# Attention value stage divided into a weights stage and a product stage, with the head loop rescheduled around them

A Trainium2 kernel in Tile, reviewed for correctness before it was run.

## The reference

~~~python
import math
import jax, jax.numpy as jnp
from jax import lax
import numpy as np
D_MODEL = 1024
BATCH = 1
SEQ = 1024
DEPTH = 1
N_M = 4
HD_M = 128
MW = N_M * HD_M
MLSTM_CHUNK = 128
CONV_W = 5
N_A = 4
HD_A = 64
AW = N_A * 2 * HD_A
D_MIX = MW + AW
Q_BLOCK = 128
REL_BUCKETS = 32
REL_MAX_DIST = 128
D_FF = 4 * D_MODEL
EPS = 1e-6
C_QK_M = 0
C_V_M = 2 * MW
C_O_M = 3 * MW
C_G = 4 * MW
C_Q_A = C_G + 4 * N_M
C_K_A = C_Q_A + AW
C_V_A = C_K_A + AW
D_IN = C_V_A + AW
kernel_name = 'hybrid_mlstm_diffattn_block'
def rms(x, g):
    xf = x.astype(jnp.float32)
    return xf * lax.rsqrt(jnp.mean(xf * xf, axis=-1, keepdims=True) + EPS) * g.astype(jnp.float32)
def t5_bucket(rel):
    nb = REL_BUCKETS // 2
    max_exact = nb // 2
    n = jnp.abs(rel)
    is_small = n < max_exact
    nf = jnp.maximum(n, 1).astype(jnp.float32)
    large = max_exact + (jnp.log(nf / max_exact) / math.log(REL_MAX_DIST / max_exact) * (nb - max_exact)).astype(jnp.int32)
    large = jnp.minimum(large, nb - 1)
    return jnp.where(rel > 0, nb, 0) + jnp.where(is_small, n, large)
def dwconv_centred(x, w, b):
    C = x.shape[-1]
    y = lax.conv_general_dilated(x, w[:, None, :].astype(x.dtype), window_strides=(1,), padding='SAME',
                                 dimension_numbers=('NWC', 'WIO', 'NWC'), feature_group_count=C)
    return y + b.astype(x.dtype)
def to_heads(t, H, d):
    B, S, _ = t.shape
    return t.reshape(B, S, H, d).transpose(0, 2, 1, 3)
def mlstm_chunkwise(q, k, v, log_i, log_f):
    B, H, S, d = q.shape
    L = MLSTM_CHUNK
    nc = S // L
    def chunks(t):
        return jnp.moveaxis(t.reshape(B, H, nc, L, *t.shape[3:]), 2, 0)
    tri = jnp.tril(jnp.ones((L, L), dtype=bool))
    def step(carry, inp):
        C, n, m = carry
        qc, kc, vc, ic, fc = inp
        b = jnp.cumsum(fc, axis=-1)
        D = jnp.where(tri, b[..., :, None] - b[..., None, :] + ic[..., None, :], -jnp.inf)
        inter = b + m[..., None]
        m_t = jnp.maximum(inter, jnp.max(D, axis=-1))
        scale = jnp.exp(inter - m_t)
        wqk = jnp.einsum('bhtd,bhsd->bhts', qc, kc) * jnp.exp(D - m_t[..., None])
        num = scale[..., None] * jnp.einsum('bhtk,bhkv->bhtv', qc, C) + jnp.einsum('bhts,bhsv->bhtv', wqk, vc)
        den = scale * jnp.einsum('bhtk,bhk->bht', qc, n) + jnp.sum(wqk, axis=-1)
        h = num / jnp.maximum(jnp.abs(den), jnp.exp(-m_t))[..., None]
        bL = b[..., -1]
        g = bL[..., None] - b + ic
        m_new = jnp.maximum(bL + m, jnp.max(g, axis=-1))
        decay = jnp.exp(bL + m - m_new)
        ws = jnp.exp(g - m_new[..., None])
        C_new = decay[..., None, None] * C + jnp.einsum('bhs,bhsk,bhsv->bhkv', ws, kc, vc)
        n_new = decay[..., None] * n + jnp.einsum('bhs,bhsk->bhk', ws, kc)
        return (C_new, n_new, m_new), h
    init = (jnp.zeros((B, H, d, d), jnp.float32), jnp.zeros((B, H, d), jnp.float32), jnp.zeros((B, H), jnp.float32))
    _, hs = lax.scan(step, init, (chunks(q), chunks(k), chunks(v), chunks(log_i), chunks(log_f)))
    return jnp.moveaxis(hs, 0, 2).reshape(B, H, S, d)
def mlstm_group(qk, v, o, gates, gate_b, norm_g):
    B, S, _ = v.shape
    q = to_heads(qk[..., :MW], N_M, HD_M).astype(jnp.float32)
    k = to_heads(qk[..., MW:], N_M, HD_M).astype(jnp.float32) * (HD_M ** -0.5)
    vh = to_heads(v, N_M, HD_M).astype(jnp.float32)
    g = gates.astype(jnp.float32).reshape(B, S, 4, N_M) + gate_b.astype(jnp.float32)
    g = g.transpose(2, 0, 3, 1)
    hf = mlstm_chunkwise(q, k, vh, g[0], jax.nn.log_sigmoid(g[1]))
    fl = lambda t: jnp.flip(t, axis=2)
    hb = fl(mlstm_chunkwise(fl(q), fl(k), fl(vh), fl(g[2]), fl(jax.nn.log_sigmoid(g[3]))))
    hs = rms(hf + hb, norm_g.reshape(N_M, 1, HD_M))
    hs = hs.transpose(0, 2, 1, 3).reshape(B, S, MW)
    return jax.nn.sigmoid(o.astype(jnp.float32)) * hs
def diff_attention_group(qa, ka, va, q_g, k_g, lam_vec, lam_init, rel_bias, sub_g):
    B, S, _ = qa.shape
    q = qa.reshape(B, S, N_A, 2, HD_A).transpose(0, 3, 2, 1, 4)
    k = ka.reshape(B, S, N_A, 2, HD_A).transpose(0, 3, 2, 1, 4)
    q = rms(q, q_g) * (HD_A ** -0.5)
    k = rms(k, k_g)
    vh = va.reshape(B, S, N_A, 2 * HD_A).transpose(0, 2, 1, 3).astype(jnp.float32)
    lv = lam_vec.astype(jnp.float32)
    lam = jnp.exp(jnp.sum(lv[0] * lv[1])) - jnp.exp(jnp.sum(lv[2] * lv[3])) + lam_init
    nq = S // Q_BLOCK
    qb = q.reshape(B, 2, N_A, nq, Q_BLOCK, HD_A).transpose(3, 0, 1, 2, 4, 5)
    starts = jnp.arange(nq, dtype=jnp.int32) * Q_BLOCK
    kpos = jnp.arange(S, dtype=jnp.int32)
    table = rel_bias.astype(jnp.float32)
    def block(args):
        qblk, start = args
        qpos = start + jnp.arange(Q_BLOCK, dtype=jnp.int32)
        bias = table[t5_bucket(kpos[None, :] - qpos[:, None])].transpose(2, 0, 1)
        logits = jnp.einsum('bmhqd,bmhkd->bmhqk', qblk, k) + bias
        p = jax.nn.softmax(logits, axis=-1)
        a = p[:, 0] - lam * p[:, 1]
        return jnp.einsum('bhqk,bhkv->bhqv', a, vh)
    out = lax.map(block, (qb, starts))
    out = out.transpose(1, 2, 0, 3, 4).reshape(B, N_A, S, 2 * HD_A)
    out = rms(out, sub_g.reshape(N_A, 1, 2 * HD_A)) * (1.0 - lam_init)
    return out.transpose(0, 2, 1, 3).reshape(B, S, AW)
def setup_inputs(seed: int = 0) -> dict:
    key = jax.random.key(seed)
    ks = jax.random.split(key, 20)
    f32 = jnp.float32
    nrm = lambda k, s, sc: jax.random.normal(k, s, f32) * sc
    forget_base = jnp.array([0.0, 1.0, 0.0, 1.0], f32)[:, None] * jnp.linspace(3.0, 6.0, N_M, dtype=f32)[None, :]
    return {
        'x': nrm(ks[0], (BATCH, SEQ, D_MODEL), 1.0),
        'norm1_g': 1.0 + nrm(ks[1], (DEPTH, D_MODEL), 0.02),
        'w_in': nrm(ks[2], (DEPTH, D_MODEL, D_IN), D_MODEL ** -0.5),
        'conv_w': nrm(ks[3], (DEPTH, CONV_W, 2 * MW), CONV_W ** -0.5),
        'conv_b': nrm(ks[4], (DEPTH, 2 * MW), 0.01),
        'gate_b': forget_base[None] + nrm(ks[5], (DEPTH, 4, N_M), 0.1),
        'mlstm_norm_g': 1.0 + nrm(ks[6], (DEPTH, MW), 0.02),
        'q_norm_g': 1.0 + nrm(ks[7], (DEPTH, HD_A), 0.02),
        'k_norm_g': 1.0 + nrm(ks[8], (DEPTH, HD_A), 0.02),
        'lambdas': nrm(ks[9], (DEPTH, 4, HD_A), 0.1),
        'diff_norm_g': 1.0 + nrm(ks[10], (DEPTH, AW), 0.02),
        'rel_bias': nrm(ks[11], (REL_BUCKETS, N_A), 0.5),
        'w_out': nrm(ks[12], (DEPTH, D_MIX, D_MODEL), D_MIX ** -0.5),
        'norm2_g': 1.0 + nrm(ks[13], (DEPTH, D_MODEL), 0.02),
        'w_ff1': nrm(ks[14], (DEPTH, D_MODEL, D_FF), D_MODEL ** -0.5),
        'w_ff2': nrm(ks[15], (DEPTH, D_FF, D_MODEL), D_FF ** -0.5),
    }
def reference(x, norm1_g, w_in, conv_w, conv_b, gate_b, mlstm_norm_g, q_norm_g, k_norm_g, lambdas,
              diff_norm_g, rel_bias, w_out, norm2_g, w_ff1, w_ff2):
    dt = x.dtype
    for l in range(DEPTH):
        lam_init = 0.8 - 0.6 * math.exp(-0.3 * l)
        h = rms(x, norm1_g[l]).astype(dt)
        p = h @ w_in[l]
        qk_m = jax.nn.silu(dwconv_centred(p[..., C_QK_M:C_V_M], conv_w[l], conv_b[l]))
        mix_a = mlstm_group(qk_m, p[..., C_V_M:C_O_M], p[..., C_O_M:C_G], p[..., C_G:C_Q_A],
                            gate_b[l], mlstm_norm_g[l])
        mix_b = diff_attention_group(p[..., C_Q_A:C_K_A], p[..., C_K_A:C_V_A], p[..., C_V_A:D_IN],
                                     q_norm_g[l], k_norm_g[l], lambdas[l], lam_init, rel_bias, diff_norm_g[l])
        mixed = jnp.concatenate([mix_a, mix_b], axis=-1).astype(dt)
        x = x + (mixed @ w_out[l]).astype(dt)
        u = rms(x, norm2_g[l]).astype(dt) @ w_ff1[l]
        u = jnp.square(jax.nn.relu(u))
        x = x + (u @ w_ff2[l]).astype(dt)
    return x
_drawn_inputs = setup_inputs
def setup_inputs(seed=0):
    import zlib
    import numpy as np
    out = dict(_drawn_inputs(seed))
    spreads = {}
    factors = {'conv_b': 8.0,
     'mlstm_norm_g': 7.942,
     'q_norm_g': 5.437,
     'k_norm_g': 5.831,
     'lambdas': 5.165,
     'diff_norm_g': 5.466,
     'norm2_g': 3.322}
    for name, (base, spread) in spreads.items():
        noise = np.random.default_rng([zlib.crc32(name.encode()), seed]).standard_normal(out[name].shape)
        drawn = base * np.exp(spread * noise) if base else spread * noise
        out[name] = __import__('jax').numpy.asarray(drawn.astype(out[name].dtype))
    for name, factor in factors.items():
        out[name] = (out[name] * factor).astype(out[name].dtype)
    return out
~~~

## The kernel before

This version passed the check below.

Parts that the change does not touch are left out, as marked.

~~~python
import math
from contextlib import ExitStack, nullcontext
import concourse.bass as bass
import concourse.tile as tile
from concourse import mybir
from concourse._compat import with_exitstack
from concourse.masks import make_identity
F32 = mybir.dt.float32
F32R = mybir.dt.float32r
AF = mybir.ActivationFunctionType
ALU = mybir.AluOpType
PSUM = bass.MemoryType.PSUM
P = 128
S = 1024
D = 1024
KT = D // P
NC = S // P
NH = 4
HB = 512
EPS = 1e-6
LAM_INIT = 0.8 - 0.6 * math.exp(-0.3 * 0)
BIG = 1e30
N_FF = 32
N_PAIR = N_FF // 2
N_FIRST = 6
NTOE = 1408
V_G1 = 0
V_CW = 8
V_CB = 48
V_MG = 56
V_DG = 60
V_G2 = 64
V_QG = 72
V_KG = 73
V_GI = 74
V_GF = 75
V_LM = 76
V_N = V_LM + 256
@with_exitstack
def hybrid_block_kernel(ctx: ExitStack, tc: tile.TileContext, xT, w_v, w_kg, w_c, w_va, w_qa, w_o, w_1, w_2, vec, rel, onehot, outT):
    nc = tc.nc
    const = ctx.enter_context(tc.tile_pool(reuse_waits="tile", name="const", bufs=1))
# ... lines 43 to 55 left out
    ident = const.tile([P, P], F32, name="ident")
    make_identity(nc, ident)
    ones = const.tile([P, P], F32, name="ones")
    nc.gpsimd.memset(ones, 1.0)
    vecs = const.tile([P, V_N], F32, name="vecs")
# ... lines 61 to 63 left out
    cst = const.tile([P, 32], F32, name="cst")
# ... lines 65 to 67 left out
    mhalf = const.tile([P, 16], F32, name="mhalf")
# ... lines 69 to 85 left out
    decb = const.tile([P, 64], F32, name="decb")
    ucol = const.tile([P, 64], F32, name="ucol")
    wcol = const.tile([P, 64], F32, name="wcol")
    fcol = const.tile([P, 64], F32, name="fcol")
    actx = ExitStack()
    apool = actx.enter_context(tc.tile_pool(reuse_waits="tile", name="apool", bufs=1))
    hhi = [apool.tile([P, S], F32R, name=f"hhi{k}") for k in range(KT)]
    hlo = [apool.tile([P, S], F32R, name=f"hlo{k}") for k in range(KT)]
    rb = apool.tile([P, S], F32, name="rb")
    rcol = apool.tile([P, NC], F32, name="rcol")
    def split_tiles(pool, tag, bufs, raw_pool, raw_bufs, lo_eng, name, width=1024):
        raw = raw_pool.tile([P, width], F32, tag="raw", name=f"raw_{name}", bufs=raw_bufs)
        hi = pool.tile([P, width], F32R, tag=f"{tag}h", name=f"hi_{name}", bufs=bufs)
        lo = pool.tile([P, width], F32R, tag=f"{tag}l", name=f"lo_{name}", bufs=bufs)
        def load(src, at, n):
            sl = slice(at, at + n)
            nc.sync.dma_start(raw[:, sl], src[:, sl])
            with issued():
# ... lines 104 to 123 left out
    wpools = [(w2ctx.enter_context(tc.tile_pool(reuse_waits="tile", name="wpool2", bufs=1)), 2)]
    wpools.append((wctx.enter_context(tc.tile_pool(reuse_waits="tile", name="wpool3", bufs=1)), 3))
# ... lines 126 to 135 left out
    gp = gctx.enter_context(tc.tile_pool(reuse_waits="tile", name="gates", bufs=1, side="right"))
    kgctx = ExitStack()
    kgp = kgctx.enter_context(tc.tile_pool(reuse_waits="tile", name="kgp", bufs=1, side="right"))
    sctx = ExitStack()
    stp = sctx.enter_context(tc.tile_pool(reuse_waits="tile", name="start", bufs=2, side="right"))
    with tc.tile_pool(reuse_waits="tile", name="ps0", bufs=8, space=PSUM) as ps0:
        acc = stp.tile([P, S], F32, name="acc", bufs=1)
        pv = [ps0.tile([P, HB], F32, tag="pv", name=f"pv{t}") for t in range(NC)]
        for _ in range(12):
            nc.tensor.matmul(pv[0][:, 0:P], ones, ones, start=True, stop=True)
        for k in range(KT):
            parts = (4, 2)[k] if k < 2 else 1
            n = S // parts
            xt = stp.tile([P, S], F32, tag="xt", name=f"xt{k}", bufs=3)
            if k % 2 == 0:
                whi, wlo, wload = wstage(f"v{k}", nc.vector)
            for i in range(parts):
                sl = slice(i * n, (i + 1) * n)
                if k == 0 and i == 0:
                    wload(w_v[0], 0, HB)
                elif k > 1 and k % 2 == 0:
                    wload(w_v[k // 2], 0, 1024)
                load = nc.sync.dma_start(xt[:, sl], xT[k][:, sl])
                if k == 0 and i == parts - 1:
                    wload(w_v[0], HB, HB)
                nc.scalar.activation(hhi[k][:, sl], xt[:, sl], AF.Copy, scale=vcol(V_G1 + k))
# ... lines 162 to 166 left out
            else:
                sq = stp.tile([P, S], F32, tag="sq", name=f"sq{k}")
# ... lines 169 to 176 left out
            for t, i in order:
                a, b = ops[i]
                nc.tensor.matmul(
                    pv[t], a[:, t * P : (t + 1) * P], b[:, o : o + HB], start=k == 0 and i == 0, stop=k == KT - 1 and i == 2
                )
            if k == 2:
# ... lines 183 to 185 left out
        vr = [stp.tile([P, S], F32, tag="xt" if i < 3 else "sq", name=f"vr{i}", bufs=3 if i < 3 else 2) for i in range(4)]
# ... lines 187 to 193 left out
    psM = mctx.enter_context(tc.tile_pool(reuse_waits="tile", name="psM", bufs=2, space=PSUM))
    psctxA = ExitStack()
    psA = psctxA.enter_context(tc.tile_pool(reuse_waits="tile", name="psA", bufs=2, space=PSUM))
    pending = []
    rate = [1, 1]
    def step():
# ... lines 200 to 202 left out
        with tc.issue_after(latest[0]):
            while n > 0 and pending:
                try:
                    next(pending[0])
# ... lines 207 to 212 left out
    def proj(src, name):
        earlier.append(copied[0])
        whi, wlo = wsplit(src, name)
        p = psA.tile([P, S], F32, tag="pj", name=f"pj_{name}")
# ... lines 217 to 224 left out
    def head_norm(pool, src, z, t, name):
        zt = z
        nc.scalar.activation(zt.rearrange("p (a b) -> p a b", a=src.shape[1]), src, AF.Copy, scale=rcol[:, t : t + 1])
        sq = pool.tile([P, 8, 64], F32, tag="zsq", name=f"zsq{name}{t}", bufs=2)
        nc.scalar.activation(sq.rearrange("p a b -> p (a b)"), zt, AF.Square)
        ss = pool.tile([P, 8], F32, tag="zss", name=f"zss{name}{t}", bufs=2)
# ... lines 231 to 235 left out
        z8 = zt.rearrange("p (a b) -> p a b", b=64)
        ends.append(lambda: nc.vector.tensor_tensor(z8, z8, ss[:, :, None].to_broadcast([P, 8, 64]), op=ALU.mult))
    ends = []
    def norm_end():
        if ends:
            ends.pop()()
    def head_turn(pool, tag, bufs, z, g, is_q):
# ... lines 243 to 246 left out
        for h in range(NH):
            p = psM.tile([P, HB], F32, tag="sA", name=f"pz{is_q}{g}{h}")
            for t in range(4):
                nc.tensor.transpose(p[:, t * P : (t + 1) * P], z[:, t, h * P : (h + 1) * P], ident)
            zz = pool.tile([P, 2, HB], F32, tag=tag, name=f"zz{is_q}{g}{h}", bufs=bufs).bitcast(F32R)
# ... lines 252 to 269 left out
    def distance_bias():
        rt = kgp.tile([32, 32], F32, name="rt")
        nc.gpsimd.memset(rt, 0.0)
        nc.sync.dma_start(rt[:, 0:NH], rel)
        rts = kgp.tile([32, 2, 32], F32R, name="rts")
# ... lines 275 to 277 left out
        for i in range(4):
            sl = slice(i * HB, (i + 1) * HB)
            oh = kgp.tile([32, HB], F32R, tag="oh", name=f"oh{i}", bufs=3)
            nc.gpsimd.dma_start(oh, onehot[:, sl])
            bt = kgp.tile([NH, HB], F32, tag="bt", name=f"bt{i}", bufs=2)
            pb = psM.tile([P, HB], F32, tag="sA", name=f"pbt{i}")
# ... lines 284 to 288 left out
    def first_norms():
        pc = psM.tile([P, HB], F32, tag="sA", name="prc")
# ... lines 291 to 300 left out
    gt = gp.tile([P, 2, 8, NC], F32, name="gt")
    z1 = gp.tile([P, 4, HB], F32, name="z1")
    zs = [kgp.tile([P, 4, HB], F32, tag="z", name=f"z{i}", bufs=2) for i in range(2)]
    pkg = {}
    for t in range(NC):
        if t < NC - 1:
            ts = (t,) if t < NC - 2 else (t, t + 1)
            for a in ts:
                pkg[a] = psA.tile([P, 2, HB], F32, tag="pj", name=f"pkg{a}")
            for n, (k, a, j) in enumerate((k, a, j) for k in range(KT) for a in ts for j in range(2)):
# ... lines 311 to 315 left out
                )
                if t == 0 and n == 3:
                    first_norms()
                if n % 8 == 7:
# ... lines 320 to 323 left out
        if t == 1:
            for i in range(2):
                pb = psM.tile([P, HB], F32, tag="sA", name=f"prb{i}")
# ... lines 327 to 332 left out
        if t == 4:
            pending.append(head_turn(kgp, "zz", 3, zs[0], 0, False))
    def gates():
        pt = psM.tile([P, HB], F32, tag="sA", name="pgt")
        for i in range(2):
            nc.tensor.transpose(pt[0:64, i * P : (i + 1) * P], gt[:, i].rearrange("p r c -> p (r c)"), ident)
        it = gp.tile([64, P], F32, name="it")
        ft = gp.tile([64, P], F32, name="ft")
        nc.vector.tensor_scalar(it, pt[0:64, 0:P], vecs[0:64, V_GI : V_GI + 1], None, op0=ALU.add)
        nc.vector.tensor_scalar(ft, pt[0:64, P : 2 * P], vecs[0:64, V_GF : V_GF + 1], None, op0=ALU.add)
        w = gp.tile([64, P], F32, name="w")
        nc.scalar.activation(w, ft, AF.Abs)
        nc.scalar.activation(w, w, AF.Exp, scale=-1.0)
        u1 = gp.tile([64, P], F32, name="u1")
        nc.vector.tensor_scalar(u1, w, 1.0, None, op0=ALU.add)
        l1 = gp.tile([64, P], F32, name="l1")
        nc.scalar.activation(l1, u1, AF.Ln)
        e1 = gp.tile([64, P], F32, name="e1")
# ... lines 351 to 359 left out
        b = gp.tile([64, P], F32, name="b")
        cm = gp.tile([64, P], F32, name="cm")
        u = it
        dirs = ((slice(0, 32), 1), (slice(32, 64), -1))
        for rows, st in dirs:
            nc.vector.tensor_tensor_scan(b[rows, ::st], ft[rows, ::st], zero[rows, ::st], 0.0, op0=ALU.add, op1=ALU.add)
        nc.vector.tensor_tensor(u, it, b, op=ALU.subtract)
        for rows, st in dirs:
            nc.vector.tensor_tensor_scan(
                cm[rows, ::st], u[rows, ::st], zero[rows, ::st], -3.0e38, op0=ALU.max, op1=ALU.add
            )
        tails = gp.tile([64, 2], F32, name="tails")
        for (rows, _), at in zip(dirs, (P - 1, 0)):
            nc.vector.tensor_copy(tails[rows, 0:1], cm[rows, at : at + 1])
            nc.vector.tensor_copy(tails[rows, 1:2], b[rows, at : at + 1])
        yield
        yield
        er = [gp.tile([1, 72], F32, name=f"er{i}") for i in range(2)]
        pe = psM.tile([P, HB], F32, tag="sA", name="pe")
# ... lines 379 to 386 left out
        mo = gp.tile([1, 72], F32, name="mo")
# ... lines 388 to 391 left out
        mprow = gp.tile([1, 64], F32, name="mprow")
# ... lines 393 to 399 left out
        pm = psM.tile([P, HB], F32, tag="sA", name="pm")
        nc.tensor.matmul(pm[0:64, 0:1], mprow, one11, start=True, stop=True)
        mp = gp.tile([64, 1], F32, name="mp")
# ... lines 403 to 409 left out
        nml = gp.tile([64, 1], F32, name="nml")
        for (rows, _), at in zip(dirs, (P - 1, 0)):
            nc.vector.tensor_scalar(nml[rows, :], mt[rows, at : at + 1], -1.0, None, op0=ALU.mult)
        dec = gp.tile([64, 1], F32, name="dec")
        nc.scalar.activation(dec, mp, AF.Exp, bias=nml)
# ... lines 415 to 421 left out
        pt = psM.tile([P, HB], F32, tag="sA", name="pt")
# ... lines 423 to 426 left out
    def row_block(src, name, lo_eng, done):
        w = [wsplit(src[i], f"{name}{i}", lo_eng) for i in range(4)]
        for tp in range(NC // 2):
            p = psA.tile([P, S], F32, tag="pj", name=f"p{name}{tp}")
# ... lines 431 to 444 left out
    norm_end()
    pending.append(head_turn(kgp, "zz", 3, zs[1], 1, False))
    pending.append(gates())
    zs.append(kgp.tile([P, 4, HB], F32, tag="z", name="z2", bufs=2))
    def qa_done(t, p):
        head_norm(kgp, p[:, None, :], (zs[2] if t < 4 else z1)[:, t % 4], t, "q")
        if t == 4:
            pending.append(distance_bias())
            pending.append(head_turn(kgp, "zz", 3, zs[2], 0, True))
    row_block(w_qa, "qa", nc.vector, qa_done)
    norm_end()
# ... lines 456 to 459 left out
    mpool = mpctx.enter_context(tc.tile_pool(reuse_waits="tile", name="mpool", bufs=1, side="right"))
    pending.append(head_turn(mpool, "qs", 2, z1, 1, True))
    pad = mpool.tile([P, S + 4], F32, name="pad")
    nc.gpsimd.memset(pad[:, 0:2], 0.0)
    nc.gpsimd.memset(pad[:, S + 2 : S + 4], 0.0)
    def conv(c, tag):
# ... lines 466 to 468 left out
        y = mpool.tile([P, S], F32, tag=tag, name=f"{tag}{c}", bufs=2)
# ... lines 470 to 476 left out
    def mlstm(h, q, k):
        va = mpool.tile([P, NC, 129], F32, tag="va", name=f"va{h}", bufs=2)
        nc.gpsimd.memset(va[:, :, 128:129], 1.0)
        nc.sync.dma_start(va[:, :, 0:128], vm_dram[:, :, h * P : (h + 1) * P].rearrange("c p v -> p c v"))
        st = mpool.tile([P, NC, 2, 129], F32, tag="st", name=f"st{h}")
        idx = lambda d, c: d * 32 + h * 8 + c
        kts = []
        for g in range(2):
            pk = psM.tile([P, HB], F32, tag="sA", name=f"pk{h}{g}")
# ... lines 486 to 488 left out
            kt = mpool.tile([P, HB], F32, tag="kt", name=f"kt{h}{g}", bufs=2)
            act(kt, pk, AF.Copy)
            kts.append(kt)
        yield
        for g in range(2):
            for i in range(4):
                c = 4 * g + i
                d0, d1 = (0 if c < NC - 1 else 1), (2 if c > 0 else 1)
                wv = mpool.tile([P, 2, 129], F32, tag="wv", name=f"wv{h}{c}", bufs=4)
# ... lines 498 to 501 left out
                pd = psM.tile([P, 2, 129], F32, tag="tot", name=f"pd{h}{c}")
# ... lines 503 to 512 left out
                if c > 0:
                    act(st[:, c - 1, 1, :], pd[:, 1, :], AF.Copy)
                if i % 2 == 1 and c < NC - 1:
                    yield
        for c in range(NC - 2, 0, -1):
# ... lines 518 to 522 left out
        for g in range(2):
            e = mpool.tile([P, 2, HB], F32, tag="e", name=f"e{h}{g}", bufs=2)
            qs = mpool.tile([P, 2, HB], F32, tag="qs", name=f"qs{h}{g}", bufs=2)
# ... lines 526 to 542 left out
            ps = psM.tile([P, HB], F32, tag="sA", name=f"ps{h}{g}")
# ... lines 544 to 549 left out
            )
            es.append((e, qs))
        yield
        if turns:
            yield from turns.pop()
        tos = []
        for g in range(2):
            e, qs = es[g]
            to = mpool.tile([P, 4, 2, 129], F32, tag="to", name=f"to{h}{g}", bufs=2)
            for i in range(4):
                c = 4 * g + i
                sl = slice(i * P, (i + 1) * P)
                pt = psM.tile([P, 2, 129], F32, tag="tot", name=f"tot{h}{c}")
# ... lines 563 to 570 left out
            nd = mpool.tile([P, 16], F32, tag="nd", name=f"nd{h}{g}", bufs=2)
# ... lines 572 to 585 left out
            nc.gpsimd.tensor_tensor(hf, hf, nd[:, 12:16][:, :, None].to_broadcast([P, 4, P]), op=ALU.mult)
            tos.append(to)
            yield
        turns.append(mlstm_turn(h, tos))
    def mlstm_turn(h, tos):
        for g in range(2):
            to = tos[g]
            po = psM.tile([P, HB], F32, tag="sA", name=f"po{h}{g}")
            for i in range(4):
                nc.tensor.transpose(po[:, i * P : (i + 1) * P], to[:, i, 0, 0:128], ident)
            mf = mpool.tile([P, HB], F32, tag="kt", name=f"mf{h}{g}", bufs=2)
# ... lines 597 to 600 left out
    for h in range(NH):
        q = conv(h, "q")
        k = conv(4 + h, "k")
        pending.append(mlstm(h, q, k))
    def va_done(t, p):
        vt = z1[:, t % 4]
# ... lines 607 to 609 left out
    drain()
    pending.append(turns.pop())
    drain()
    mpctx.close()
# ... lines 614 to 619 left out
    tpool = bctx.enter_context(tc.tile_pool(reuse_waits="tile", name="tpool", bufs=1, side="right"))
    mix = [[None] * KT for _ in range(2)]
    mix[0][NH:] = [tpool.tile([P, 2, HB], F32R, name=f"mix0{NH + h}") for h in range(NH)]
    spctx = ExitStack()
    spool = spctx.enter_context(tc.tile_pool(reuse_waits="tile", name="spool", bufs=1))
    psctx = ExitStack()
    psB = psctx.enter_context(tc.tile_pool(reuse_waits="tile", name="psB", bufs=1, space=PSUM))
    for tag, bufs in (("pl", 2), ("pav", 1), ("pw", 1)):
        psB.tile([P, S if tag == "pl" else HB], F32, tag=tag, name=f"{tag}_first", bufs=bufs)
    def output_gates():
        for h in range(NH):
            whi, wlo = wsplit(w_c[8 + h], f"o{h}", nc.vector if h < 2 else nc.gpsimd)
            for g in range(2):
                sl = slice(g * HB, (g + 1) * HB)
                p = psB.tile([P, HB], F32, tag="pw", name=f"po{h}{g}")
                for k in range(KT):
                    kt = slice(k * P, (k + 1) * P)
                    mm3(p, whi[:, kt], wlo[:, kt], hhi[k][:, sl], hlo[k][:, sl], k == 0, k == KT - 1)
                    if k == 3:
                        yield
                mf = spool.tile([P, HB], F32, tag="mf", name=f"mfo{h}{g}")
                loaded[0] = nc.sync.dma_start(mf, mf_dram[h][g]).ins
                so = spool.tile([P, HB], F32, tag="so", name=f"so{h}{g}")
                nc.vector.tensor_tensor(so, p, rb[:, sl], op=ALU.mult)
                nc.scalar.activation(so, so, AF.Tanh, scale=0.5)
                nc.vector.scalar_tensor_tensor(so, so, 1.0, mf, op0=ALU.add, op1=ALU.mult)
                mm = spool.tile([P, 2, HB], F32R, tag="mm", name=f"mm{h}{g}")
                nc.scalar.activation(mm[:, 0], so, AF.Copy)
                nc.gpsimd.tensor_tensor(mm[:, 1], so, mm[:, 0].bitcast(F32), op=ALU.subtract)
                nc.gpsimd.dma_start(mx_dram[h][g], mm.bitcast(F32))
                yield
    class Item:
        pass
    items = []
    for half in range(2):
        for h in range(NH):
            head = Item()
            for qi in range(4):
                it = Item()
                it.h, it.half, it.qi, it.qb, it.head = h, half, qi, 4 * half + qi, head
                items.append(it)
    def att_load(it):
        h, half, hd = it.h, it.half, it.head
        hd.q = tpool.tile([P, 2, 2, HB], F32R, tag="q", name=f"q{half}{h}", bufs=2)
        for r in range(2):
            nc.gpsimd.dma_start(hd.q[r * 64 : r * 64 + 64], q_dram[h][half])
        hd.kk = tpool.tile([P, 2, S], F32R, tag="kk", name=f"kk{half}{h}", bufs=2)
        for g in range(2):
            nc.gpsimd.dma_start(
                hd.kk[:, :, g * HB : (g + 1) * HB], k_dram[h][g].rearrange("i p m t -> (i p) m t")
            )
        hd.toe = tpool.tile([P, NTOE], F32, tag="toe", name=f"toe{half}{h}", bufs=2)
        first = h * 2048 + 128 * (4 - 4 * half)
        nc.sync.dma_start(hd.toe, bass.AP(tensor=bt_dram.tensor, offset=bt_dram.offset + first, ap=[[1, P], [1, NTOE]]))
        hd.v = tpool.tile([P, NC, P], F32, tag="v", name=f"v{half}{h}", bufs=2)
        nc.sync.dma_start(hd.v, va_dram[:, :, h * P : (h + 1) * P].rearrange("c p v -> p c v"))
    def att_logits(it):
        h, qi, qb, hd = it.h, it.qi, it.qb, it.head
        it.sm = sm = tpool.tile([P, 8], F32, tag="sm", name=f"sm{qb}{h}", bufs=4)
        it.l = []
        for m in range(2):
            pl = psB.tile([P, S], F32, tag="pl", name=f"pl{qb}{h}{m}", bufs=2)
            for i in range(2):
                for kh in range(2):
                    sl = slice(kh * HB, (kh + 1) * HB)
                    nc.tensor.matmul(
                        pl[:, sl], hd.q[:, m, i, qi * P : (qi + 1) * P], hd.kk[:, m, sl], start=i == 0, stop=i == 1
                    )
            lt = tpool.tile([P, S], F32, tag=f"l{m}", name=f"l{qb}{h}{m}", bufs=3)
            off = 128 * (3 - qi)
            nc.vector.tensor_tensor_reduce(
                lt, pl, hd.toe[:, off : off + S], 1.0, 3.0e38, ALU.add, ALU.min, sm[:, m : m + 1]
            )
            nc.scalar.activation(lt, lt, AF.Exp, bias=sm[:, m : m + 1], scale=-1.0, accum_out=sm[:, 2 + m : 3 + m])
            it.l.append(lt)
    def att_values(it):
        h, qb, sm = it.h, it.qb, it.sm
        s0, s1, rc = sm[:, 2:3], sm[:, 3:4], sm[:, 4:5]
        nc.vector.reciprocal(rc, s1)
        nc.vector.tensor_scalar(rc, rc, s0, nlam, op0=ALU.mult, op1=ALU.mult)
        a = it.l[0]
        nc.vector.scalar_tensor_tensor(a, it.l[1], rc, a, op0=ALU.mult, op1=ALU.add)
        ats = []
        for j2 in range(2):
            pa = psB.tile([P, HB], F32, tag="pa", name=f"pa{qb}{h}{j2}", bufs=2)
            for j in range(4):
                nc.tensor.transpose(pa[:, j * P : (j + 1) * P], a[:, (4 * j2 + j) * P : (4 * j2 + j + 1) * P], ident)
            at = tpool.tile([P, HB], F32, tag="at", name=f"at{qb}{h}{j2}", bufs=2)
            if j2 == 0:
                nc.vector.tensor_copy(at, pa)
            else:
                nc.scalar.activation(at, pa, AF.Copy)
            ats.append(at)
        pav = psB.tile([P, HB], F32, tag="pav", name=f"pav{qb}{h}")
        for c in range(NC):
            at = ats[c // 4][:, (c % 4) * P : (c % 4 + 1) * P]
            nc.tensor.matmul(pav[:, 0:P], at, it.head.v[:, c], start=c == 0, stop=c == NC - 1)
        it.on = tpool.tile([P, P], F32, tag="on", name=f"on{qb}{h}", bufs=6)
        nc.scalar.activation(it.on, pav[:, 0:P], AF.Square, accum_out=sm[:, 5:6])
        nc.gpsimd.tensor_scalar(sm[:, 6:7], s0, s0, P * EPS, op0=ALU.mult, op1=ALU.mult)
        nc.gpsimd.tensor_tensor(sm[:, 7:8], sm[:, 5:6], sm[:, 6:7], op=ALU.add)
        rsqrt(sm[:, 7:8], sm[:, 7:8], 1)
        nc.vector.tensor_scalar(it.on, pav[:, 0:P], sm[:, 7:8], None, op0=ALU.mult)
    def att_turn(items):
        h, half = items[0].h, items[0].half
        po = psB.tile([P, HB], F32, tag="pav", name=f"pt{half}{h}")
        for it in items:
            nc.tensor.transpose(po[:, it.qi * P : (it.qi + 1) * P], it.on, ident)
        pr = po.rearrange("p (b t) -> p b t", t=P)[:, :, ::-1]
        mv = mix[half][NH + h].rearrange("p i (b t) -> p i b t", t=P)
        nc.scalar.activation(mv[:, 0], pr, AF.Copy, scale=dg[:, h : h + 1])
        nc.vector.scalar_tensor_tensor(
            mv[:, 1], pr, dg[:, h : h + 1], mv[:, 0].bitcast(F32), op0=ALU.mult, op1=ALU.subtract
        )
    def load_mix(half):
        for h in range(NH):
            mix[half][h] = opool.tile([P, 2, HB], F32R, tag=f"mix{h}", name=f"mix{half}{h}")
            nc.gpsimd.dma_start(mix[half][h], mx_dram[h][half])
    r2, acc = {}, {}
    def out_product(half, psum):
        sl = slice(half * HB, (half + 1) * HB)
        acc[half] = opool.tile([P, HB], F32, tag="yacc", name=f"yacc{half}")
        order = (0, 1, 2, 3, 4, 5, 6, 7) if half == 0 else (4, 5, 6, 0, 1, 2, 3, 7)
        ps, ws = {}, {}
        def load(n):
            if n < KT:
                ws[n] = split(opool, w_o[n], "wo", opool, 3, 2, nc.gpsimd if half == 0 else nc.vector, f"wo{half}{n}")
                if half == 0:
                    nc.sync.dma_start(y[half][n], xT[n][:, sl])
        def part(n, first, end):
            if first == 0:
                if half == 1:
                    load(n)
                else:
                    load(n + 2)
                ps[n] = psum(n)
            (whi, wlo), p = ws[n], ps[n]
            for j in range(first, end):
                k = order[j]
                kt = slice(k * P, (k + 1) * P)
                mm3(p, whi[:, kt], wlo[:, kt], mix[half][k][:, 0], mix[half][k][:, 1], j == 0, j == KT - 1)
        if half == 0:
            load(0)
            load(1)
            yield
        else:
            part(0, 0, KT - 1)
            part(1, 0, KT // 2)
            yield
            part(1, KT // 2, KT - 1)
        for n in range(KT):
            if half == 1 and n < 2:
                part(n, KT - 1, KT)
            else:
                part(n, 0, KT // 2)
                yield
                part(n, KT // 2, KT)
            p = ps[n]
            yt = y[half][n]
            if half == 1:
                nc.sync.dma_start(yt, xT[n][:, sl])
            nc.vector.tensor_tensor(yt, p, yt, op=ALU.add)
            if n == 0:
                nc.scalar.activation(acc[half], yt, AF.Square)
            else:
                sq = opool.tile([P, HB], F32, tag="ysq", name=f"ysq{half}{n}", bufs=1)
                nc.scalar.activation(sq, yt, AF.Square)
                nc.vector.tensor_tensor(acc[half], acc[half], sq, op=ALU.add)
            nc.scalar.dma_start(y_dram[half][n], yt)
            yield
    def row_norms(half):
        pc = psF.tile([P, HB], F32, tag="q2", name=f"pr2{half}")
        for t in range(4):
            nc.tensor.matmul(pc[:, t : t + 1], acc[half][:, t * P : (t + 1) * P], ones[:, 0:1], start=True, stop=True)
        rc = mpool2.tile([P, 4], F32, tag="rc", name=f"rc2{half}")
        nc.vector.tensor_scalar(rc, pc[:, 0:4], D * EPS, None, op0=ALU.add)
        rsqrt(rc, rc, 4)
        yield
        p = psF.tile([P, HB], F32, tag="q3", name=f"pb2{half}")
        for t in range(4):
            nc.tensor.matmul(p[:, t * P : (t + 1) * P], rc[:, t : t + 1].to_broadcast([P, P]), ident, start=True, stop=True)
        r2[half] = mpool2.tile([P, HB], F32, tag=("v", "w")[half], name=f"r2{half}")
        nc.vector.tensor_copy(r2[half], p)
    att_load(items[0])
    pending.append(output_gates())
    rate[0] = 1
    for _ in range(5):
        step()
    rate[0] = 0.8
    for n in range(34):
        if n < 32:
            att_logits(items[n])
        if n % 4 == 1 and n + 3 < 32:
            with tc.issue_after(loaded[0]):
                att_load(items[n + 3])
        if n % 4 == 2 and n > 2:
            att_turn(items[n - 6 : n - 2])
        if n == 14:
            drain()
            spctx.close()
            w2ctx.close()
            actx.close()
            ypool = ctx.enter_context(tc.tile_pool(reuse_waits="tile", name="ypool", bufs=1))
            yq = [[ypool.tile([P, 2, HB], F32, tag=f"y0_{j}", name=f"y0_{j}") for j in range(KT // 2)]]
            y = [[yq[0][n // 2][:, n % 2] for n in range(KT)]]
            cctx = ExitStack()
            opool = cctx.enter_context(tc.tile_pool(reuse_waits="tile", name="opool", bufs=1))
            mix[1][NH:] = [opool.tile([P, 2, HB], F32R, name=f"mix1{NH + h}") for h in range(NH)]
            load_mix(0)
            work = out_product(0, lambda n: psB.tile([P, HB], F32, tag="pw", name=f"pw0{n}"))
            next(work)
        if n == 17:
            rate[0] = 1
            pending.append(work)
        step()
        if n > 1:
            att_values(items[n - 2])
    drain()
    load_mix(1)
    def psum1(n):
        if n < 2:
            return psB.tile([P, HB], F32, tag=("pw", "pa")[n], name=f"pw1{n}", bufs=n + 1)
        return psF.tile([P, HB], F32, tag=f"q{4 + n % 4}", name=f"pw1{n}")
    work = out_product(1, psum1)
    next(work)
    att_turn(items[28:32])
    bctx.close()
    mctx2, fctx = ExitStack(), ExitStack()
    mpool2 = mctx2.enter_context(tc.tile_pool(reuse_waits="tile", name="mpool2", bufs=1, side="right"))
    y1pool = mctx2.enter_context(tc.tile_pool(reuse_waits="tile", name="y1pool", bufs=1, side="right"))
    xctx = ExitStack()
    xpool = xctx.enter_context(tc.tile_pool(reuse_waits="tile", name="xpool", bufs=1, side="right"))
    yq.append([y1pool.tile([P, 2, HB], F32, tag=f"y1_{j}", name=f"y1_{j}") for j in range(KT // 2)])
    y.append([yq[1][n // 2][:, n % 2] for n in range(KT)])
    def parts(pool, name, shape, tag=None, bufs=1):
        return [pool.tile(shape, F32R, tag=f"{tag or name}{x}", name=f"{name}{x}", bufs=bufs) for x in "hl"]
    def cut_hi(dst, src, idx=slice(None)):
        nc.scalar.activation(dst[0][idx], src, AF.Copy)
    def cut_lo(dst, src, idx=slice(None)):
        nc.vector.tensor_tensor(dst[1][idx], src, dst[0][idx].bitcast(F32), op=ALU.subtract)
    def cut(*args):
        cut_hi(*args)
        cut_lo(*args)
    xf = {i: parts(xpool, f"x{i}", [P, 4, HB]) for i in (1, 2)}
    wa = [parts(mpool2, f"wa{i}", [P, 2, HB]) for i in range(2)]
    wb, we = (parts(mpool2, n, [P, 2, HB]) for n in ("wb", "we"))
    wd = [parts(mpool2, f"wd{i}", [P, HB]) for i in range(2)]
    raw_e, raw_o = {}, {}
    def load_e(c, again=False):
        raw_e[c] = mpool2.tile([P, 2, HB], F32, tag="re", name=f"re{c}{'b' if again else ''}", bufs=2)
        nc.sync.dma_start(raw_e[c].rearrange("p a b -> p (a b)"), w_1[2 * c])
    def load_o(c):
        if c % 2 == 0:
            raw_o[c] = mpool2.tile([P, 2, HB], F32, tag="ro", name=f"ro{c}")
        else:
            raw_o[c] = ypool.tile([P, 2, HB], F32, tag="y0_0", name=f"ro{c}")
        nc.sync.dma_start(raw_o[c].rearrange("p a b -> p (a b)"), w_1[2 * c + 1])
    def w_a(c):
        return (*wa, wb, we)[c] if c < 4 else wa[c % 2]
    def normed(l, j):
        for n in (2 * j, 2 * j + 1):
            nc.vector.scalar_tensor_tensor(y[l][n], y[l][n], g2[:, n : n + 1], r2[l], op0=ALU.mult, op1=ALU.mult)
    def block(k, l):
        return [yq[l][2 * k], yq[l][2 * k + 1]]
    def x_part(i, src, j):
        return xf[i], src[j], (slice(None), slice(2 * j, 2 * j + 2))
    load_e(0)
    load_e(1)
    next(work)
    psctx.close()
    psF = ctx.enter_context(tc.tile_pool(reuse_waits="tile", name="psF", bufs=1, space=PSUM))
    norms = row_norms(0)
    next(norms)
    for n, _ in enumerate(work):
        if n == 1:
            next(norms, None)
        if 2 <= n < 6:
            j = n - 2
            normed(0, j)
            cut(*x_part(1 + j // 2, block(j // 2, 0), j % 2))
        if 5 <= n < 9:
            cut(w_a(n - 5), raw_e[n - 5])
            if n < 7:
                load_e(n - 3)
    cctx.close()
    x2pool = fctx.enter_context(tc.tile_pool(reuse_waits="tile", name="x2pool", bufs=1))
# ... lines 906 to 909 left out
    def when(t, f, *args):
        table.append((t, len(table), f, args))
    bank = {}
    def product(p, wf, wi, i, start, stop):
        for k in range(4):
            kt = slice(k * P, (k + 1) * P)
            wh, wl = (x[wi][:, kt] for x in wf)
            xh, xl = (x[:, k] for x in xf[i])
            go = start and k == 0
            nc.tensor.matmul(p, wh, xh, start=go, stop=False, skip_group_check=True)
            nc.tensor.matmul(p, wh, xl, start=False, stop=False, skip_group_check=True)
            nc.tensor.matmul(p, wl, xh, start=False, stop=stop and k == 3, skip_group_check=True)
    def psum(c, x):
        q = 4 * (c % 2) + x
        if x == 0 and c < N_FIRST:
            q = (0, 1, 4, 5, 6, 7)[c]
        bank[c, x] = psF.tile([P, HB], F32, tag=f"q{q}", name=f"m{c}_{x}")
        return bank[c, x]
    at = lambda i: (slice(None), i)
    ops = {
        1: lambda c: product(psum(c, 0), w_a(c), at(0), 1, True, True),
        2: lambda c: product(bank[c, 0], w_a(c), at(1), 2, False, True),
        6: lambda c: product(psum(c, 1), wb, at(0), 6, True, True),
        5: lambda c: product(psum(c, 2), we, at(1), 5, True, True),
        7: lambda c: product(psum(c, 3), we, at(0), 7, True, True),
        3: lambda c: product(bank[c, 2], wb, at(1), 3, False, True),
        4: lambda c: product(bank[c, 3], wd[c % 2], at(slice(None)), 4, False, True),
    }
    ends_at, begin = {}, {}
# ... lines 939 to 954 left out
    def mlp_tile(tag, c, bufs=1):
        return mpool2.tile([P, HB], F32, tag=tag, name=f"{tag}_{c}", bufs=bufs)
# ... lines 957 to 967 left out
    def new_sq1(c):
        sq1[c] = y1pool.tile([P, 2, HB], F32, tag="y1_0", name=f"sq1_{c}")
# ... lines 970 to 984 left out
    def c22(c):
        sq2[c] = y1pool.tile([P, 2, HB], F32, tag="y1_1", name=f"sq2_{c}")
# ... lines 987 to 991 left out
    def sums1(c):
        gs1[c] = y1pool.tile([P, 2, HB], F32, tag="y1_2", name=f"gs1_{c}")
        nc.vector.tensor_tensor(gs1[c][:, 0], sq2[c][:, 1], sq1[c][:, 1], op=sub)
        nc.vector.tensor_tensor(gs1[c][:, 1], sq1[c][:, 0], sq1[c][:, 1], op=sub)
    def sums2(c):
        gs2[c] = y1pool.tile([P, 2, HB], F32, tag="y1_3", name=f"gs2_{c}")
# ... lines 998 to 1035 left out
    parts_of = {
        "a": lambda c: (w_a(c), raw_e[c]),
        "d": lambda c: (wd[c % 2], raw_o[c][:, 1]),
        "u": lambda c: (wb, raw_e[c][:, 0], at(0)),
        "3": lambda c: (wb, raw_e[c][:, 1], at(1)),
        "e": lambda c: (we, raw_o[c]),
    }
# ... lines 1043 to 1121 left out
    NJ = N_PAIR // 2
# ... lines 1123 to 1126 left out
    def open_za():
        xctx.close()
        zpools["a"] = mctx2.enter_context(tc.tile_pool(reuse_waits="tile", name="zapool", bufs=1, side="right"))
    def open_z():
        fctx.close()
        zpools["z"] = ctx.enter_context(tc.tile_pool(reuse_waits="tile", name="zpool", bufs=1))
    when(ends_at[2, N_PAIR - 1], open_za)
    when(T2, open_z)
    def z_tile(name, tag, bufs=1, pool="z"):
        return zpools[pool].tile([P, 2, HB], F32, tag=tag, name=name, bufs=bufs)
# ... lines 1137 to 1160 left out
    def fetch(s):
        i, j = steps[s]
        graw[s] = ypool.tile([P, 2, HB], F32, tag=f"y0_{(s + 1) % 4}", name=f"g{i}_{j}")
# ... lines 1164 to 1170 left out
    def z_step(s):
        i, j = steps[s]
        x = 4 * (i in (6, 5, 3))
        if i in (1, 6, 5, 7) and j == 0:
            for n in range(4):
                banks[x + n] = psF.tile([P, HB], F32, tag=f"q{x + n}", name=f"z{i}_{n}")
# ... lines 1177 to 1179 left out
        for b, n in loop:
# ... lines 1181 to 1183 left out
            gh, gl = (t[:, b] for t in g_part(s)[0])
            go = i in (1, 6, 5, 7) and j == 0 and b == 0
            end = j == NJ - 1 and b == 1
            nc.tensor.matmul(p, wh, gh, start=go, stop=False, skip_group_check=True)
            nc.tensor.matmul(p, wh, gl, start=False, stop=False, skip_group_check=True)
            nc.tensor.matmul(p, wl, gh, start=False, stop=end, skip_group_check=True)
    res = {}
    def y1_half(n, name):
        return y1pool.tile([P, HB], F32, tag=name, name=name)
    def residual(k, l, n):
        res[k, l, n] = zpools["z"].tile([P, HB], F32, tag="res", name=f"res{k}{l}_{n}", bufs=4)
# ... lines 1195 to 1198 left out
    def room(d, n, name, tag):
        if n % 2 == 0:
            t = y1pool.tile([P, 2, HB], F32, tag=f"y1_{tag + n // 2}", name=f"{name}{n}")
# ... lines 1202 to 1225 left out
    for s, (i, j) in enumerate(steps):
# ... lines 1227 to 1242 left out
        if i in (2, 3):
            when(t - 6.4, load_zt, i, j)
        if i in wanted and 0 <= j - wanted[i][2] < 4:
            when(t + 0.2, residual, *wanted[i][:2], j - wanted[i][2])
        if i == 4 and 3 <= j < 7:
            when(t + 0.3, lambda n: nc.gpsimd.tensor_tensor(zv[n], zv[n], res[1, 0, n], op=add), j - 3)
        if j == NJ - 1:
# ... lines 1250 to 1266 left out
def kernel(x, norm1_g, w_in, conv_w, conv_b, gate_b, mlstm_norm_g, q_norm_g, k_norm_g, lambdas,
# ... lines 1268 to 1289 left out
    vec[:, V_QG] = np.tile(np.asarray(q_norm_g)[0], 2)
    vec[:, V_KG] = np.tile(np.asarray(k_norm_g)[0], 2)
# ... lines 1292 to 1311 left out
    for name, a in ins.items():
        arrays[f"in_{name}_dram"] = a
        args.append(nc.dram_tensor(f"in_{name}_dram", a.shape, mybir.dt.from_np(a.dtype), kind="ExternalInput").ap())
    out = nc.dram_tensor("out_0_dram", (KT, P, S), F32, kind="ExternalOutput").ap()
# ... lines 1316 to 1321 left out
~~~

## The change

The change divides the second half of each attention item in two. `att_weights` forms the differential weights and transposes them, and `att_product` multiplies them by V and normalises one trip later. TensorE then does not have to wait for the PSUM evacuation of the transposes before it starts the value product. The `at` tiles get four buffers, the loop gains one trip, and `att_turn` moves one trip later to follow the products.

~~~diff
--- before.py
+++ after.py
@@ -691,29 +691,32 @@
                 lt, pl, hd.toe[:, off : off + S], 1.0, 3.0e38, ALU.add, ALU.min, sm[:, m : m + 1]
             )
             nc.scalar.activation(lt, lt, AF.Exp, bias=sm[:, m : m + 1], scale=-1.0, accum_out=sm[:, 2 + m : 3 + m])
             it.l.append(lt)
-    def att_values(it):
+    def att_weights(it):
         h, qb, sm = it.h, it.qb, it.sm
         s0, s1, rc = sm[:, 2:3], sm[:, 3:4], sm[:, 4:5]
         nc.vector.reciprocal(rc, s1)
         nc.vector.tensor_scalar(rc, rc, s0, nlam, op0=ALU.mult, op1=ALU.mult)
         a = it.l[0]
         nc.vector.scalar_tensor_tensor(a, it.l[1], rc, a, op0=ALU.mult, op1=ALU.add)
-        ats = []
+        it.ats = []
         for j2 in range(2):
             pa = psB.tile([P, HB], F32, tag="pa", name=f"pa{qb}{h}{j2}", bufs=2)
             for j in range(4):
                 nc.tensor.transpose(pa[:, j * P : (j + 1) * P], a[:, (4 * j2 + j) * P : (4 * j2 + j + 1) * P], ident)
-            at = tpool.tile([P, HB], F32, tag="at", name=f"at{qb}{h}{j2}", bufs=2)
+            at = tpool.tile([P, HB], F32, tag="at", name=f"at{qb}{h}{j2}", bufs=4)
             if j2 == 0:
                 nc.vector.tensor_copy(at, pa)
             else:
                 nc.scalar.activation(at, pa, AF.Copy)
-            ats.append(at)
+            it.ats.append(at)
+    def att_product(it):
+        h, qb, sm = it.h, it.qb, it.sm
+        s0 = sm[:, 2:3]
         pav = psB.tile([P, HB], F32, tag="pav", name=f"pav{qb}{h}")
         for c in range(NC):
-            at = ats[c // 4][:, (c % 4) * P : (c % 4 + 1) * P]
+            at = it.ats[c // 4][:, (c % 4) * P : (c % 4 + 1) * P]
             nc.tensor.matmul(pav[:, 0:P], at, it.head.v[:, c], start=c == 0, stop=c == NC - 1)
         it.on = tpool.tile([P, P], F32, tag="on", name=f"on{qb}{h}", bufs=6)
         nc.scalar.activation(it.on, pav[:, 0:P], AF.Square, accum_out=sm[:, 5:6])
         nc.gpsimd.tensor_scalar(sm[:, 6:7], s0, s0, P * EPS, op0=ALU.mult, op1=ALU.mult)
@@ -805,16 +808,18 @@
     rate[0] = 1
     for _ in range(5):
         step()
     rate[0] = 0.8
-    for n in range(34):
+    for n in range(35):
         if n < 32:
             att_logits(items[n])
+        if n > 2:
+            att_product(items[n - 3])
         if n % 4 == 1 and n + 3 < 32:
             with tc.issue_after(loaded[0]):
                 att_load(items[n + 3])
-        if n % 4 == 2 and n > 2:
-            att_turn(items[n - 6 : n - 2])
+        if n % 4 == 3 and n > 3:
+            att_turn(items[n - 7 : n - 3])
         if n == 14:
             drain()
             spctx.close()
             w2ctx.close()
@@ -831,10 +836,10 @@
         if n == 17:
             rate[0] = 1
             pending.append(work)
         step()
-        if n > 1:
-            att_values(items[n - 2])
+        if 1 < n < 34:
+            att_weights(items[n - 2])
     drain()
     load_mix(1)
     def psum1(n):
         if n < 2:
~~~

## The check

The check is the build for the chip, then a run in the instruction-level simulator with its race detector on. The run must end, and the outputs must be finite and agree with the reference within bounds. The ways it can end:

A. it passes
B. a data race: two accesses to the same memory (SBUF, PSUM or DRAM) that nothing orders, a PSUM bank conflict among them
C. a semaphore race: a wait that different increments can meet, or an increment or clear that is not ordered with a wait and can change what the wait sees
D. deadlock or hang: instructions wait on each other for ever, whether the build finds the cycle, the simulator stops, or the run times out
E. NaN or inf turns up in an output or on the way
F. wrong values: finite, but they differ from the reference by more than the check allows
G. a read of memory that was never written or still holds another tile's data, or an access out of bounds
H. the build refuses the kernel: no space, an operand or instruction that the hardware rules do not allow, or a check of the builder such as low-precision accumulation
I. the chip stops the program with an error

## The review, before the run

**Item indices.** `att_weights(items[n - 2])` under `1 < n < 34` covers items 0 to 31. `att_product(items[n - 3])` for n = 3 to 34 also covers 0 to 31. `att_turn(items[n - 7 : n - 3])` runs at n = 7, 11, …, 31 for items 0 to 27. The call after the loop takes 28 to 31. Every turn comes after its four products.

**`sm`, bufs=4.** Trip n writes `sm` of item n in `att_logits`. Items n-1, n-2 and n-3 are still live. Item n-4 had its last use in `att_product` on trip n-1. Four slots are exactly enough.

**`at`, bufs=4.** Two tiles per item are written at the end of trip n and read by the product on trip n+1. Safe.

**`on`, bufs=6.** At most five tiles are live, because product 4g+4 is traced just before the turn of group g. Item 4g+6 reuses the slot of item 4g two trips later. Safe.

**`v`, bufs=2.** Head g+2 is loaded at n = 4g+5, and the last read of head g moves to n = 4g+6. The old code also traced that load before the last read, within one trip. The DMA waits for the release, and nothing that the product needs depends on this DMA. Head g+2 is first needed at n = 4g+8. No cycle.

**PSUM.** `pl` takes four banks, `pa` two, `pav` one and `pw` one, so eight as before. `pav` is shared by `att_product` and `att_turn`, which follow one another. Each product opens with `start=c == 0` and closes before the turn's transposes.

**SBUF.** `at` grows by 4 KiB per partition. `tpool` comes to about 102 KiB. `apool` is about 68 KiB and `spool` 8 KiB. `wpool2` is perhaps 24 KiB, and the constants take a few more. That is close to the roughly 208 KiB that the Trainium skill's SBUF page gives as usable. It seems to fit, but the omitted lines leave some risk.

**Output product of half 0 (least trusted).** `out_product(0, …)` reads `mix[0][4..7]`, which `att_turn` writes. `next(work)` at n = 14 only does the two loads. At n = 17, `pending.append(work)` is followed by `step()` at rate 1, and that trip traces `part(0, 0, 4)` with `mix[0][0..3]`. At n = 18 the next `step()` traces `part(0, 4, 8)`. With `order = (0, …, 7)` this ends by reading `mix[0][7]`.

One advance per trip fits the generator's length: 16 yields plus the final stop make 17 advances, and trips 17 to 33 are 17 trips.

`mix[0][7]` is head 3 of half 0, written by `att_turn(items[12:16])`. Before the change, that turn ran at n = 18 (`n % 4 == 2`), above `step()` in the same trip, so it was just in time. Now it needs n - 7 = 12, which is n = 19. The trigger `if n == 17:` did not move.

The three matmuls per k in `mm3` for k = 7 of output block 0 are therefore traced at n = 18, one trip before the only writes of that tile. Dependencies follow trace order. The later write is ordered after the read as a write-after-read, and nothing makes the matmul wait for the data. The tile has no earlier writer, since `load_mix(0)` fills only `mix[0][0..3]`.

Its `tpool` bytes on the right side are either fresh or left from pools closed earlier, such as `mpool`. The simulator should refuse the read or meet the NaN fill. The builder might stop earlier, because the tile has no slot before its first write.

The other mix tiles are in time. `mix[0][4..6]` are written at n = 7, 11 and 15. `mix[1][4..6]` are written at 23, 27 and 31, before `out_product(1)`. `mix[1][7]` is written by the turn after the loop, and `part(n, KT - 1, KT)` reads it only after that.

**Numerics.** The arithmetic is unchanged.

Chances: A 6%, B 2%, C 1%, D 8%, E 7%, F 6%, G 58%, H 11%, I 1%.

Forecast: G.

## The result

The version read memory that it had not written, or went out of bounds.

~~~text
RuntimeError: Attempt to read data for sbuf tensor mix07_3288 (id: 304) accessed memory that's uninitialized
~~~

## The repair

A later version passed the same check. Against the failing version:

~~~diff
--- before.py
+++ after.py
@@ -827,19 +827,19 @@
             ypool = ctx.enter_context(tc.tile_pool(reuse_waits="tile", name="ypool", bufs=1))
             yq = [[ypool.tile([P, 2, HB], F32, tag=f"y0_{j}", name=f"y0_{j}") for j in range(KT // 2)]]
             y = [[yq[0][n // 2][:, n % 2] for n in range(KT)]]
             cctx = ExitStack()
             opool = cctx.enter_context(tc.tile_pool(reuse_waits="tile", name="opool", bufs=1))
             mix[1][NH:] = [opool.tile([P, 2, HB], F32R, name=f"mix1{NH + h}") for h in range(NH)]
             load_mix(0)
             work = out_product(0, lambda n: psB.tile([P, HB], F32, tag="pw", name=f"pw0{n}"))
             next(work)
-        if n == 17:
+        if n == 18:
             rate[0] = 1
             pending.append(work)
         step()
         if 1 < n < 34:
             att_weights(items[n - 2])
     drain()
     load_mix(1)
     def psum1(n):
         if n < 2:
~~~

## Why

The tensor in the message, `mix07`, is the tile made by `name=f"mix0{NH + h}"` with h = 3. It is `mix[0][7]`, attention head 3 of half 0.

**The writer.** The only code shown that writes this tile is `att_turn`, through `mv`. Half 0, head 3 is items 12 to 15. Before the change, `att_turn(items[n - 6 : n - 2])` under `n % 4 == 2` reached those items at n = 18. The change delays each product by one trip, so the call became `att_turn(items[n - 7 : n - 3])` under `n % 4 == 3`. It now reaches them at n = 19.

**The reader.** `out_product(0, ...)` is a generator advanced by `step()`. At n = 14, `next(work)` runs `load(0)`, `load(1)` and stops at the first yield. The next advance traces `part(0, 0, 4)`, which reads `mix[0][0]` to `mix[0][3]`. The one after traces `part(0, 4, 8)`, which ends with `mix[0][7]`. `work` was still queued under `if n == 17:`, and `step()` follows in the same trip.

**The trip.** The body of `step` is partly left out, but the two runs fix the trip. The earlier version passed with the turn at n = 18, so its `part(0, 4, 8)` came no sooner than the `step()` of that trip, which follows the turn. The changed version queues and steps `work` on the same trips, and its read came before the turn at n = 19. That leaves the `step()` at n = 18.

**The message.** When those matmuls were traced, the tile had no earlier write for them to wait on. `load_mix(0)` fills only `mix[0][0]` to `mix[0][3]`. The later `att_turn` writes could only be ordered after the read. The read therefore met bytes that nothing had written, and the tool reported "accessed memory that's uninitialized".

**The repair.** `if n == 18:` replaces `if n == 17:`, which moves `pending.append(work)` one trip later. At one advance per trip, `part(0, 0, 4)` then falls at n = 18 and `part(0, 4, 8)` at n = 19, where `att_turn` stands above `step()`. This restores the old order of writer before reader, so it is a cure and not a way of quieting the check.

The advances still fit. `work` needs 17 more after `next(work)`, and trips 18 to 34 are 17 trips; the `drain()` after the loop would finish any remainder. `rate[0] = 1` moves only because it shares the `if`; the code shown queues nothing else between the `drain()` at n = 14 and `work`. The split into `att_weights` and `att_product`, the four `at` buffers and the longer loop all stay in the passing version, so none of them is at fault alone.

**Not settled.** The message names the tile but not the instruction. That the reader is a `mm3` matmul follows from the code, since the only other read of the tile shown comes after a write within `att_turn`. Where the tile's bytes lay at that moment is not shown.

## On a chip

Yes, by the code: the matmuls for k = 7 of output block 0 are traced before the tile's only writer and have no data to wait for, so TensorE would multiply whatever the SBUF bytes held and carry it into that block of `y[0]` and, through `acc[0]`, into the second norm of half 0. The Trainium skill's "Trainium Architecture — The Big Picture" says that engines synchronise only through semaphores, so nothing else would hold the read back. No chip run is shown.

## The review in hindsight

The review was right in both letter and cause. The deciding step was to take the consumer outside the edited functions, find which trip reads `mix[0][7]`, and set it against the shifted `att_turn`: "Now it needs n - 7 = 12, which is n = 19. The trigger `if n == 17:` did not move."

One link was looser than it needed to be. The rate of one advance per trip was supported by "One advance per trip fits the generator's length", although the lines of `step` that set the rate are left out. A firmer argument was at hand. The earlier version passed with its turn at n = 18, so the read could not have come sooner than the `step()` of that trip. That left only the question whether it came on trip 18 or later.

The checks on `sm`, `at`, `on`, `v` and the PSUM banks agree with the later version, which keeps all of them and passes.

## What to carry to other kernels

When a pipeline stage is delayed by a trip, list every consumer of what it finally writes, including generators started by a fixed trip number elsewhere in the loop, and recount the trip of each first read. Check the tightest pair first: here the old code wrote and read the tile in the same trip, so a delay of one trip was enough to break it. Automatic dependencies follow the order in which the code is traced, so a read traced before its only writer gets no wait for the data.
